# A change to a kernel

A Trainium2 kernel in Tile. Each change is traced through the code before it is run; then its result is given, and at the end why.

## The inputs

From the reference program:

~~~python
D_MODEL = 1024
BATCH = 1
SEQ = 1024
DEPTH = 2
GRID_W = 64
CTX_LEN = 256
HEAD_DIM = 64
ROPE_THETA = 10000.0
EPS = 1e-6
Q_BLOCK = 128
NEG_INF = -1e30
ATTN_SCALE = HEAD_DIM ** -0.5
A_HEADS = 8
A_KV_HEADS = 2
B_HEADS = 8
B_KV_HEADS = 2
B_WINDOW = 128
C_WIDTH = 512
C_CONV = 31
D_HEADS = 8
NA_KH = 8
NA_KW = 16
A_Q = A_HEADS * HEAD_DIM
A_KV = A_KV_HEADS * HEAD_DIM
B_Q = B_HEADS * HEAD_DIM
B_KV = B_KV_HEADS * HEAD_DIM
D_W = D_HEADS * HEAD_DIM
EVEN_WIDTHS = (A_Q, A_KV, A_KV, A_Q, B_Q, B_KV, B_KV, B_Q)
ODD_WIDTHS = (C_WIDTH, C_WIDTH, C_WIDTH, D_W, D_W, D_W, D_W)
EVEN_IN = sum(EVEN_WIDTHS)
ODD_IN = sum(ODD_WIDTHS)
EVEN_MIX = A_Q + B_Q
ODD_MIX = C_WIDTH + D_W
kernel_name = "hybrid_dit_ctx_prefix_attn_conv_natten"
_drawn_inputs = setup_inputs
def setup_inputs(seed: int = 0) -> dict:
    key = jax.random.key(seed)
    ks = jax.random.split(key, 24)
    n_even = (DEPTH + 1) // 2
    n_odd = DEPTH // 2
    f32 = jnp.float32
    def nrm(k, shape, scale):
        return jax.random.normal(k, shape, f32) * scale
    return {
        "x": nrm(ks[0], (BATCH, SEQ, D_MODEL), 1.0),
        "c": nrm(ks[1], (BATCH, D_MODEL), 1.0),
        "ctx": nrm(ks[2], (BATCH, CTX_LEN, D_MODEL), 1.0),
        "c_ctx": nrm(ks[3], (D_MODEL,), 1.0),
        "mod_w": nrm(ks[4], (DEPTH, D_MODEL, 3 * D_MODEL), 0.5 * D_MODEL ** -0.5),
        "mod_b": nrm(ks[5], (DEPTH, 3 * D_MODEL), 0.02),
        "norm_g": 1.0 + nrm(ks[6], (DEPTH, D_MODEL), 0.05),
        "ev_w_in": nrm(ks[7], (n_even, D_MODEL, EVEN_IN), D_MODEL ** -0.5),
        "ev_w_out": nrm(ks[8], (n_even, EVEN_MIX, D_MODEL), EVEN_MIX ** -0.5),
        "a_q_gain": 1.0 + nrm(ks[9], (n_even, HEAD_DIM), 0.05),
        "a_k_gain": 1.0 + nrm(ks[10], (n_even, HEAD_DIM), 0.05),
        "b_sink": nrm(ks[11], (n_even, B_HEADS), 0.5),
        "od_w_in": nrm(ks[12], (n_odd, D_MODEL, ODD_IN), D_MODEL ** -0.5),
        "od_w_out": nrm(ks[13], (n_odd, ODD_MIX, D_MODEL), ODD_MIX ** -0.5),
        "c_dw_w": nrm(ks[14], (n_odd, C_CONV, C_WIDTH), C_CONV ** -0.5),
        "c_dw_b": nrm(ks[15], (n_odd, C_WIDTH), 0.02),
        "c_ln_g": 1.0 + nrm(ks[16], (n_odd, C_WIDTH), 0.05),
        "c_ln_b": nrm(ks[17], (n_odd, C_WIDTH), 0.02),
        "d_rpb": nrm(ks[18], (n_odd, D_HEADS, 2 * NA_KH - 1, 2 * NA_KW - 1), 0.1),
        "final_g": 1.0 + nrm(ks[19], (D_MODEL,), 0.05),
    }
def setup_inputs(seed=0):
    import zlib
    import numpy as np
    out = dict(_drawn_inputs(seed))
    spreads = {}
    factors = {'ctx': 3.721,
     'mod_b': 5.993,
     'norm_g': 7.612,
     'a_q_gain': 8.0,
     'a_k_gain': 8.0,
     'b_sink': 8.0,
     'c_dw_b': 38.571,
     'c_ln_g': 23.102,
     'c_ln_b': 59.881,
     'd_rpb': 21.711}
    for name, (base, spread) in spreads.items():
        noise = np.random.default_rng([zlib.crc32(name.encode()), seed]).standard_normal(out[name].shape)
        drawn = base * np.exp(spread * noise) if base else spread * noise
        out[name] = __import__('jax').numpy.asarray(drawn.astype(out[name].dtype))
    for name, factor in factors.items():
        out[name] = (out[name] * factor).astype(out[name].dtype)
    return out
~~~

## The kernel

This version passes the check below. Parts that the changes do not touch are left out, as marked.

~~~python
import numpy as np
from contextlib import ExitStack
from itertools import chain
import concourse.bass as bass
import concourse.tile as tile
from concourse import mybir
from concourse._compat import with_exitstack
from concourse.masks import make_identity
F32 = mybir.dt.float32
F32R = mybir.dt.float32r
ALU = mybir.AluOpType
AF = mybir.ActivationFunctionType
# ... lines 13 to 15 left out
P = 128
DK = 8
# ... lines 18 to 20 left out
EPS = 1e-6
SCALE = 0.125
NEG = -1.0e30
CHUNKS = ((0, 256), (256, 512), (768, 512))
# ... lines 25 to 32 stand in the diff
ORDER = (2, 3, 0, 1)
QORD = (2, 3, 4, 0, 5, 6, 1, 7, 8, 9)
class Group:
    def __init__(self, **k):
        self.__dict__.update(k)
@with_exitstack
def tile_kernel(ctx: ExitStack, tc: tile.TileContext, a, out):
    nc = tc.nc
    VE, SC, GP, PE, SY = nc.vector, nc.scalar, nc.gpsimd, nc.tensor, nc.sync
    cp = ctx.enter_context(tc.tile_pool(name="cp", bufs=1, reuse_waits="tile"))
    bigp = ctx.enter_context(tc.tile_pool(name="bigp", bufs=5))
    dp = ctx.enter_context(tc.tile_pool(name="dp", bufs=1, space=DRAM))
    ps = ctx.enter_context(tc.tile_pool(name="ps", bufs=2, space=PSUM))
# ... lines 46 to 52 stand in the diff
            tag = ("pp", "mx")[turn[0] // 2 % 2]
        return ps.tile([P, 512], F32, tag=tag, name=name, bufs=BUFS[tag])
    uid = [0]
    def nm(s):
        uid[0] += 1
        return f"{s}_{uid[0]}"
    def dram(name, shape, dt=F32):
        return dp.tile(shape, dt, tag=name, name=name)
    def const(name, shape, eng=SY, pool=None):
        t = (pool or cp).tile(shape, F32, tag=name, name=name)
        eng.dma_start(t, a[name])
        return t
    cc = const("cc", [P, DK, 2])
# ... lines 66 to 77 left out
    SC.activation(cth, cc, AF.Tanh, scale=0.5)
    VE.scalar_tensor_tensor(cth, cth, 1.0, cc, op0=ALU.add, op1=ALU.mult)
    VE.tensor_scalar(csil, cth, 0.5, None, op0=ALU.mult)
    csr = cp.tile([P, DK, 4], F32R, tag="csr", name="csr")
    VE.tensor_copy(csr[:, :, 0:2], csil)
    VE.tensor_tensor(csr[:, :, 2:4], csil, csr[:, :, 0:2].bitcast(F32), op=ALU.subtract)
    modT = [cp.tile([P, 24, 2], F32, tag=f"modT{l}", name=f"modT{l}") for l in range(2)]
    gs = [cp.tile([P, DK, 2], F32, tag=f"gs{l}", name=f"gs{l}") for l in range(2)]
    def mod_half(pool, l, part, j):
        pb = bank("pp", nm("pm"))
        c0 = part * 1024 + j * 512
        for d2 in range(4):
            k = (part * 8 + j * 4 + d2) % 3
            w = kvp.tile([P, NTOK], F32, tag=("KA", "KB", "VH")[k], name=nm("mw"))
# ... lines 92 to 97 left out
        SC.copy(row, pb[0:2, :])
# ... lines 99 to 103 left out
        dst = modT[l][:, o : o + 4, :]
        VE.tensor_tensor(dst, trv, modb[:, l, o : o + 4, None].broadcast_to([P, 4, 2]), op=ALU.add)
        if part == 1:
            VE.scalar_tensor_tensor(gs[l][:, j * 4 : j * 4 + 4, :], dst, 1.0,
                                    normg[:, l, j * 4 : j * 4 + 4, None].broadcast_to([P, 4, 2]),
                                    op0=ALU.add, op1=ALU.mult)
    def mod_half_v(pool, l, part, j, conds):
        c0 = part * 1024 + j * 512
        accs = [pool.tile([P, 512], F32, tag="macc", name=nm("macc"), bufs=2) for _ in conds]
        pre = []
        for dk in range(DK):
            if solo[0] and dk % 2 == 0:
                mk[0] = (mk[0] + 1) % 3
                w2 = kvp.tile([P, NTOK], F32, tag=("KA", "KB", "VH")[mk[0]], name=nm("mw"))[:, 0:1024]
                w2 = w2.rearrange("p (d n) -> p d n", d=2)
                SY.dma_start(w2, a["mod_w"][l, dk * P : (dk + 2) * P, c0 : c0 + 512].rearrange("(d p) n -> p d n", d=2))
# ... lines 120 to 125 stand in the diff
            for q, t in zip(conds, accs):
                if dk == 0:
                    VE.tensor_scalar(t, w, csil[:, dk, q : q + 1], None, op0=ALU.mult)
                else:
                    VE.scalar_tensor_tensor(t, w, csil[:, dk, q : q + 1], t, op0=ALU.mult, op1=ALU.add)
# ... lines 131 to 133 left out
        for n_, (q, t) in enumerate(zip(conds, accs)):
            if solo[0]:
                th = kvp.tile([P, 512], F32R, tag="QH", name=nm("mh"), bufs=3)
                tl = kvp.tile([P, 512], F32R, tag="QL", name=nm("ml"), bufs=3)
            else:
                th = a0.tile([P, 512], F32R, tag="ph", name=nm("mh"), bufs=LOOK0 + 1)
                tl = a0.tile([P, 512], F32R, tag="pl", name=nm("ml"), bufs=LOOK0 + 1)
            split(t, th, tl, "s", "g")
# ... lines 142 to 146 left out
            VE.tensor_tensor(modT[l][:, o : o + 4, q], tr[:, n_ * 8 : n_ * 8 + 8].rearrange("p (i c) -> p i c", c=2)[:, :, 0],
                             modb[:, l, o : o + 4], op=ALU.add)
            if part == 1:
                js = slice(j * 4, j * 4 + 4)
                VE.scalar_tensor_tensor(gs[l][:, js, q], modT[l][:, o : o + 4, q], 1.0, normg[:, l, js],
                                        op0=ALU.add, op1=ALU.mult)
        yield
    def newton_rsqrt(pool, v, n, tag):
        r = pool.tile([P, 16], F32, tag=tag + "r", name=nm("nr"), bufs=2)
        t = pool.tile([P, 16], F32, tag=tag + "t", name=nm("nt"), bufs=2)
        GP.tensor_tensor(r[:, :n], v, mhalf[:, :n], op=ALU.pow)
        VE.tensor_tensor(t[:, :n], r[:, :n], v, op=ALU.mult)
        VE.tensor_tensor(t[:, :n], t[:, :n], r[:, :n], op=ALU.mult)
# ... lines 160 to 162 left out
    def rstd_steps(pool, accs, n, tag, inv=1.0):
        nb = n // P
        tr = bank("tr", nm("trs"))
        for b in range(nb):
            for k, acc in enumerate(accs):
                PE.matmul(tr[:, 2 * b : 2 * b + 2], acc[:, b * P : (b + 1) * P], ones, start=(k == 0),
                          stop=(k == len(accs) - 1))
        v = pool.tile([P, 8], F32, tag="rbv", name=nm("rbv"), bufs=2)
        VE.tensor_scalar(v[:, :nb], tr[:, 0 : 2 * nb].rearrange("p (b two) -> p b two", two=2)[:, :, 0],
                         inv, EPS, op0=ALU.mult, op1=ALU.add)
        r = newton_rsqrt(pool, v[:, :nb], nb, "rb")
        yield
        yield
        bc = bank(tag, nm("bc"))
        for b in range(nb):
            PE.matmul(bc[:, b * P : (b + 1) * P], r[:, b : b + 1].broadcast_to([P, P]), ident, start=True, stop=True)
        return bc
    def run(gen):
        while True:
            try:
                next(gen)
            except StopIteration as e:
                return e.value
# ... lines 186 to 192 left out
    def Hs(h, part, tok, n, dk):
        c = 0 if tok < 256 else (1 if tok < 768 else 2)
        o = tok - CHUNKS[c][0]
        return h[c][part][:, dk, o : o + n]
    def split(src, hi, lo, heng="s", leng="g"):
        if heng == "s":
            SC.copy(hi, src)
        else:
            VE.tensor_copy(hi, src)
        (GP if leng == "g" else VE).tensor_tensor(lo, src, hi.bitcast(F32), op=ALU.subtract)
    def make_h(l, c, xs, bc, h):
        cond = 1 if c == 0 else 0
# ... lines 205 to 212 stand in the diff
        PE.matmul(o, ll, rh, start=False, stop=last)
    def load_w(pool, src, c0, nco, width, bufs, leng=lambda dk: "g", dks=range(DK), rb=3):
        wh, wl = {}, {}
        for dk in dks:
            raw = pool.tile([P, width], F32, tag="wr", name=nm("wr"), bufs=rb)
            SY.dma_start(raw[:, :nco], src[dk * P : (dk + 1) * P, c0 : c0 + nco])
            h = pool.tile([P, width], F32R, tag="wh", name=nm("wh"), bufs=bufs)
            lo = pool.tile([P, width], F32R, tag="wl", name=nm("wl"), bufs=bufs)
            split(raw[:, :nco], h[:, :nco], lo[:, :nco], "s", leng(dk))
            wh[dk] = h
            wl[dk] = lo
        return wh, wl
    def silu2(psrc, dst):
# ... lines 226 to 232 stand in the diff
        k_tiles(kvp)
    def v_tiles(VH, VL):
        GP.memset(VH[:, :, 64:128].bitcast(F32), 1.0)
        Vs.append((VH, VL))
    def k_tiles(pool):
        KA = pool.tile([P, NTOK], F32R, tag="KA", name=nm("KAt"))
        KB = pool.tile([P, NTOK], F32R, tag="KB", name=nm("KBt"))
        GP.memset(KB[64:68, :].bitcast(F32), 1.0)
# ... lines 241 to 250 left out
    def attn_prep(pool, g):
        QH = pool.tile([P, 512], F32R, tag="QH", name=nm("QH"), bufs=3)
        QL = pool.tile([P, 512], F32R, tag="QL", name=nm("QL"), bufs=3)
        g.QH, g.QL = QH, QL
        g.load_q(QH, QL)
        for _ in range(4):
            yield
        mp = pool.tile([P, 4, 4], F32, tag="mp", name=nm("mp"), bufs=2)
        yield from g.maxes(QH, mp)
        nr = 12 if g.sink is not None else 4
# ... lines 261 to 263 left out
        if g.sink is not None:
            sk1, sk8 = g.sink
            VE.tensor_tensor(m8, m8, sk8, op=ALU.max)
        VE.tensor_scalar(nmt[:, 0:4], m8, -1.0, None, op0=ALU.mult)
        if g.sink is not None:
            se = pool.tile([P, 4], F32, tag="se", name=nm("se"), bufs=2)
            VE.scalar_tensor_tensor(se, nmt[:, 0:4].bitcast(F32), SCALE, sk1, op0=ALU.mult, op1=ALU.add)
            SC.activation(se, se, AF.Exp)
            VE.tensor_copy(nmt[:, 4:8], se)
            VE.tensor_tensor(nmt[:, 8:12], se, nmt[:, 4:8].bitcast(F32), op=ALU.subtract)
        for _ in range(3):
            yield
        tr2 = bank("tr", nm("trn"))
# ... lines 277 to 283 stand in the diff
        pend = []
        cnt = [0]
        def flush():
            g, t, ph, pl = pend.pop(0)
            k, q0, n, _ = g.tiles[t]
            if t == 0:
                g.ov = bank("ov", nm("ov"))
                if g.load_v is not None:
# ... lines 292 to 297 left out
            PE.matmul(o, VH[:, k, :], pl[:, :n], start=False, stop=(last and g.sink is None))
            if last:
                if g.sink is not None:
                    PE.matmul(g.ov, g.skm(), g.QL[0:76, :], start=False, stop=True)
                r1 = pool.tile([P, 8, 32], F32, tag="r1", name=nm("r1"), bufs=1)
                r8 = pool.tile([P, 8], F32, tag="r8", name=nm("r8"), bufs=2)
                rb = pool.tile([P, 256], F32, tag="rb", name=nm("rb"), bufs=1)
# ... lines 305 to 308 left out
                VE.transpose(rb, r8[:, :, None].broadcast_to([P, 8, 32]))
                g.finish(g.ov, rb)
        for p in preps[:2]:
            for n_, _ in enumerate(p):
                if n_ % 2:
                    yield
        for gi, g in enumerate(groups):
# ... lines 316 to 320 left out
        for g, t in items:
# ... lines 322 to 325 left out
            st = bank("st", nm("st"))
# ... lines 327 to 353 left out
    def weave(main, nmain, fill, nfill, last=True):
        done = 0
        for k in range(nmain):
            next(main, None)
            while done * nmain < (k + 1) * nfill:
                next(fill, None)
                done += 1
        for _ in fill:
            pass
        if last:
            for _ in main:
                pass
# ... lines 366 to 376 left out
    a0 = a0x.enter_context(tc.tile_pool(name="a0", bufs=1, reuse_waits="tile"))
    sink = const("sink", [P, 8], SC, kvp)
    sink8 = kvp.tile([P, 8], F32, tag="sink8", name="sink8")
    VE.tensor_scalar(sink8, sink, 8.0, None, op0=ALU.mult)
    def load_kd(u):
        load_k(u, Kd[u][:, 0, :], Kd[u][:, 1, :])
    def group0(u, qb):
        isb = u >= 2
        def load_q(QH, QL):
            src = Qd[u][qb].rearrange("(e d) s a t -> d s e (a t)", e=2)
# ... lines 387 to 439 left out
        def finish(ov, rb):
            y = a0.tile([P, 2, P], F32, tag="y", name=nm("y"), bufs=1)
            for e in range(2):
                es = slice(e * 64, (e + 1) * 64)
                VE.tensor_tensor(y[es], den(ov[0:64, :], e), rb[es, :].rearrange("p (a q) -> p a q", a=2),
                                 op=ALU.mult)
            VE.scalar_tensor_tensor(y, y, 0.5, g.gt, op0=ALU.mult, op1=ALU.mult)
            fs, ts = slice(2 * u, 2 * u + 2), slice(qb * P, (qb + 1) * P)
            if u != ORDER[-1]:
                st_ = a0.tile([P, 2, 2, P], F32R, tag="ost", name=nm("ost"), bufs=2)
                split(y, st_[:, 0], st_[:, 1], "s", "v")
                for s_ in range(2):
                    SY.dma_start(Od[:, s_, fs, ts], st_[:, s_].bitcast(F32))
            else:
                c = 0 if qb < 2 else (1 if qb < 6 else 2)
                o = qb * P - CHUNKS[c][0]
                split(y, oh[c][0][:, fs, o : o + P], oh[c][1][:, fs, o : o + P], "s", "v")
# ... lines 457 to 460 left out
        g.prep = attn_prep(kvp, g)
        return g
    def attn0(u):
        load_kd(u)
        yield from attn_gen(a0, [group0(u, qb) for qb in QORD], 6, LOOK0)
    NSTEP = ((16, 168), (12, 84))
    with ExitStack() as p0x:
# ... lines 468 to 474 stand in the diff
            xraw = {}
            def load_x(c):
                t0, n = CHUNKS[c]
                if c == 2:
                    tags = ["pf"] * 2 + ["ph"] * 3 + ["pl"] * 3
                    xraw[c] = [a0.tile([P, n], F32, tag=t, name=nm("xr2"), bufs=2 if t == "pf" else LOOK0 + 1) for t in tags]
                else:
                    t = st0.tile([P, DK, n], F32, tag=f"xr{c}", name=f"xr{c}")
                    xraw[c] = [t[:, dk, :] for dk in range(DK)]
                    for d in range(0, DK, 4):
                        (SC, SY)[XQ].dma_start(t[:, d : d + 4, :],
                                     a["cT"][:, d : d + 4, :] if c == 0 else a["xT"][:, d : d + 4, 0:n])
                    return
                for dk in range(DK):
                    SC.dma_start(xraw[c][dk], a["xT"][:, dk, t0 - 256 : t0 - 256 + n])
            def norm_x(c):
                n = CHUNKS[c][1]
                acc = kvp.tile([P, 512], F32, tag="QH", name=nm("acc"), bufs=3)
                for dk in range(DK):
                    if dk == 0:
                        SC.activation(acc[:, :n], xraw[c][0], AF.Square)
                    else:
                        sq = kvp.tile([P, 512], F32, tag="QL", name=nm("sq"), bufs=3)
                        SC.activation(sq[:, :n], xraw[c][dk], AF.Square)
                        VE.tensor_tensor(acc[:, :n], acc[:, :n], sq[:, :n], op=ALU.add)
                return acc
            def norm_bc(c, acc):
                n = CHUNKS[c][1]
                return run(rstd_steps(st0, [acc], n, "st"))[:, :n]
            accs, bcs, mh = [], [], [(0, 0), (0, 1), (1, 0), (1, 1)]
            for ev in PLAN:
                if ev in "01":
                    load_x(int(ev))
                elif ev == "p":
                    SC.dma_start(modb, a["mod_b"])
                    SC.dma_start(normg, a["norm_g"])
                elif ev == "n":
                    accs.append(norm_x(len(accs)))
                elif ev == "w":
                    w0 = load_w0("ev_qkv", ORDER[0], 384)
                elif ev == "m":
                    mod_half(st0, 0, *mh.pop(0))
                elif ev == "b":
                    bcs.append(norm_bc(len(bcs), accs[len(bcs)]))
            load_x(2)
            for c in range(3):
                if c == 2:
                    bcs.append(norm_bc(2, norm_x(2)))
# ... lines 523 to 529 stand in the diff
        identr = a0.tile([P, P], F32R, tag="identr", name="identr")
        cst = a0.tile([P, 512], F32, tag="pf", name="cst", bufs=2)
        SY.dma_start(cst[:, 0:256], a["k_bt"].rearrange("p a b -> p (a b)"))
        SY.dma_start(cst[0:76, 256:384], a["k_sk"])
        VE.tensor_copy(bmt, cst[:, 0:256].rearrange("p (a b) -> p a b", a=2))
        VE.tensor_copy(sk, cst[0:76, 256:384])
        VE.tensor_copy(identr, ident)
        tails = []
        beat = [0]
        mark = [None]
# ... lines 540 to 546 stand in the diff
                        next(mods, None)
        gw = {}
        def load_g0(u):
            wh, wl = {}, {}
            for d2 in range(4):
                h_ = a0.tile([P, 2, 256], F32R, tag="ph", name=nm("gh"), bufs=LOOK0 + 1)
                l_ = a0.tile([P, 2, 256], F32R, tag="pl", name=nm("gl"), bufs=LOOK0 + 1)
                raw = a0.tile([P, 2, 256], F32, tag="pf", name=nm("gr"), bufs=2)
                SY.dma_start(raw, a["ev_g"][2 * d2 * P : (2 * d2 + 2) * P, u * 256 : (u + 1) * 256]
                             .rearrange("(d p) n -> p d n", d=2))
                split(raw, h_, l_)
# ... lines 558 to 568 stand in the diff
                    mm3(pp[:, :n], wh[dk][:, ms_], wl[dk][:, ms_], Hs(h, 0, t0, n, dk), Hs(h, 1, t0, n, dk),
                        dk == 0, dk == DK - 1)
                    if dk % 3 == 1:
                        tick()
                        yield
                sg = ap.tile([P, 640], F32, tag="rt2", name=nm("sg"), bufs=2)
                silu2(pp[:, :n], sg[:, :n])
                mark[0] = SY.dma_start(Gs[u][:, m, t0 : t0 + n], sg[:, :n])
                for _ in range(2):
                    if tails:
                        qk_tail(*tails.pop(0))
        def proj_qkv(u, w):
            wh, wl = w or load_w0("ev_qkv", u, 384)
            for jp in range(5):
                pc = ap.tile([P, 2, 384], F32, tag="pc", name=nm("pc"), bufs=3)
                for jj in range(2):
                    j = 2 * jp + jj
                    pp = bank("pp", nm("pq"))
                    for dk in range(DK):
                        mm3(pp[:, :384], Hs(h, 0, j * P, P, dk), Hs(h, 1, j * P, P, dk), wh[dk], wl[dk],
                            dk == 0, dk == DK - 1)
                        if dk % 3 == 1:
                            tick()
                            yield
                    SC.copy(pc[:, jj, :], pp[:, 0:384])
                    if len(tails) > 2:
                        qk_tail(*tails.pop(0))
                p5 = pc[:, :, 0:320].rearrange("p j (h d) -> p j h d", d=64)
                t2 = ap.tile([P, 2, 5, 64], F32, tag="rt2", name=nm("rt2"), bufs=2)
                if u < 2:
                    SC.activation(t2, p5, AF.Square)
                    ss = ap.tile([P, 16], F32, tag="ss", name=nm("ss"), bufs=2)
                    s10 = ss[:, 0:10].rearrange("p (j h) -> p j h", j=2)
                    VE.tensor_reduce(s10, t2, axis=AX.X, op=ALU.add)
                    VE.tensor_scalar(ss[:, 0:10], ss[:, 0:10], 1.0 / 64.0, EPS, op0=ALU.mult, op1=ALU.add)
# ... lines 604 to 610 stand in the diff
                GP.tensor_tensor(vs[:, 1], pc[:, :, 320:384], vs[:, 0].bitcast(F32), op=ALU.subtract)
                SY.dma_start(Vd[u][:, :, 2 * jp : 2 * jp + 2], vs.bitcast(F32))
                if jp > 0:
                    s4 = p5.rearrange("p j h (i two) -> p j h i two", two=2)
                    d4 = t2.rearrange("p j h (i two) -> p j h i two", two=2)
                    k4 = kcs[:, 1, 2 * jp - 2 : 2 * jp, :].rearrange("p j (i two) -> p j i two", two=2)
                    for e in range(2):
                        for jj in range(2):
                            VE.tensor_tensor(d4[:, jj, :, :, e], s4[:, jj, :, :, 1 - e],
                                             k4[:, jj, None, :, e].broadcast_to([P, 5, 32]), op=ALU.mult)
                    VE.tensor_tensor(p5, p5, kcs[:, 0, 2 * jp - 2 : 2 * jp, None, :].broadcast_to([P, 2, 5, 64]),
                                     op=ALU.mult)
                    GP.tensor_tensor(p5, p5, t2, op=ALU.add)
                for jj in range(2):
                    tails.append((u, 2 * jp + jj, pc[:, jj, :]))
        def qk_tail(u, j, pc):
# ... lines 627 to 630 left out
            split(tr[:, 0:384], qs[:, 0, :], qs[:, 1, :], "s", "v")
            SY.dma_start(Qd[u][j].rearrange("p a b t -> p a (b t)"), qs[:, :, 0:256].bitcast(F32))
            mark[0] = SY.dma_start(Kd[u][:, :, j * P : (j + 1) * P], qs[0:64, :, 256:384].bitcast(F32))
        def mod_steps():
            for part in (2,):
                for j in range(2):
                    yield from mod_half_v(ap, 0, part, j, (0, 1))
            for part in range(3):
# ... lines 639 to 660 stand in the diff
        early = [f for f in range(DK) if f // 2 != U1]
        final = [2 * U1, 2 * U1 + 1]
        x1 = []
        def load_oh():
            for c in range(3):
                t0, n = CHUNKS[c]
                oh[c] = new_h(c)
                for s_ in range(2):
                    for f0, f1 in ((0, final[0]), (final[1] + 1, DK)):
                        if f0 < f1:
                            SY.dma_start(oh[c][s_][:, f0:f1, :].bitcast(F32), Od[:, s_, f0:f1, t0 : t0 + n])
                            yield
            for c in range(3):
                t0, n = CHUNKS[c]
                x1.append(op_.tile([P, DK, n], F32, tag=f"x1_{c}", name=nm("x1"), bufs=1))
                SC.dma_start(x1[c], a["cT"] if c == 0 else a["xT"][:, :, t0 - 256 : t0 - 256 + n])
                yield
        WO = 8
        def out0(fs, e, c, wh, wl):
            n = CHUNKS[c][1]
            es = slice(e % 2 * P, (e % 2 + 1) * P)
            cond = 1 if c == 0 else 0
            pp = bank("pp", nm("po"))
            for f in fs:
                mm3(pp[:, :n], wh[f][:, es], wl[f][:, es], oh[c][0][:, f, :], oh[c][1][:, f, :], f == fs[0], f == fs[-1])
                if (f - fs[0]) % 3 == 1:
                    yield
            VE.scalar_tensor_tensor(x1[c][:, e, :], pp[:, :n], modT[0][:, 16 + e, cond : cond + 1], x1[c][:, e, :],
                                    op0=ALU.mult, op1=ALU.add)
        def out0_early():
            for e2 in range(4):
                w = load_w(op_, a["ev_wo"], e2 * 256, 256, 256, WO, dks=early)
# ... lines 693 to 722 stand in the diff
    fg = const("fg", [P, DK])
    Gc = dram("Gc", [P, 4, NLAT])
    Oc = dram("Oc", [P, 2, 4, NLAT])
    Uc = dram("Uc", [P, 4, NLAT])
# ... lines 727 to 731 left out
    with ExitStack() as l1x:
        wp = l1x.enter_context(tc.tile_pool(name="wp", bufs=1, reuse_waits="tile"))
        WB = 11
        lp = l1x.enter_context(tc.tile_pool(name="l1", bufs=1, reuse_waits="tile"))
        ident8 = lp.tile([P, P], F32R, tag="ident8", name="ident8")
        VE.tensor_scalar(ident8, ident, 8.0, None, op0=ALU.mult)
        def pair(name):
            return lp.tile([P, 2, 512], F32R, tag="pair", name=nm(name), bufs=4)
        def stage(name):
            turn[1] += 1
            if solo[0] and turn[1] % 2:
# ... lines 743 to 746 left out
        def proj1(wh, wl, m, c):
            t0, n = CHUNKS[c]
            pp = bank("pp", nm("p1"))
            es = slice(m * P, (m + 1) * P)
            for dk in range(DK):
                mm3(pp[:, :n], wh[dk][:, es], wl[dk][:, es], Hs(h1, 0, t0, n, dk), Hs(h1, 1, t0, n, dk),
# ... lines 753 to 760 left out
        def conv_proj(vp, i, U):
            GP.memset(U[:, 0:15], 0.0)
            GP.memset(U[:, NLAT + 15 : NLAT + 30], 0.0)
            for part, nco in ((0, 256), (256, 128)):
                wh, wl = load_w(wp, a["od_cv"], i * 384 + part, nco, 256, WB)
                for c in (1, 2):
                    t0, n = CHUNKS[c]
# ... lines 768 to 799 left out
        def ln_steps(vp, c):
# ... lines 801 to 815 left out
            for i in range(4):
# ... lines 817 to 819 left out
                else:
                    sq = vp.tile([P, 512], F32, tag="sql", name=nm("sql"), bufs=2)
# ... lines 822 to 825 left out
            bc = yield from rstd_steps(vp, [s1], 512, "st", 2.0)
            SC.copy(s2, bc)
            yield
            for i in range(4):
# ... lines 830 to 835 left out
                VE.scalar_tensor_tensor(uc[:, i], th, 1.0, uc[:, i], op0=ALU.add, op1=ALU.mult)
                VE.scalar_tensor_tensor(uc[:, i], uc[:, i], 0.25, gc, op0=ALU.mult, op1=ALU.mult)
                sp = pair("spo")
                split(uc[:, i], sp[:, 0], sp[:, 1], "s", "v")
                SY.dma_start(Oc[:, :, i, cs], sp.bitcast(F32))
                yield
        def d_proj(i):
            wh, wl = load_w(wp, a["od_d"], i * 512, 256, 256, WB)
            for m, dst in ((0, QD[i]), (1, KD[i])):
                for c in ((1, 2), (1, 2, 0))[m]:
                    t0, n = CHUNKS[c]
                    pp = yield from proj1(wh, wl, m, c)
                    sp = stage("sp")
                    split(pp[:, :n], sp[:, 0, :n], sp[:, 1, :n], "s", "v")
                    o = t0 - 256 if m == 0 else t0
                    SY.dma_start(dst[:, :, o : o + n], sp[:, :, :n].bitcast(F32))
            wh, wl = load_w(wp, a["od_d"], i * 512 + 256, 256, 256, WB)
            for c in (1, 2, 0):
                t0, n = CHUNKS[c]
                pp = yield from proj1(wh, wl, 0, c)
                vT = half("vT")
                SC.copy(vT[:, :n], pp[:, :n])
                if c > 0:
                    sg = half("sgd")
                    pp = yield from proj1(wh, wl, 1, c)
                    silu2(pp, sg)
                    SY.dma_start(GD[i][:, t0 - 256 : t0 - 256 + n], sg)
# ... lines 863 to 865 left out
                for j in range(n // P):
                    PE.transpose(tr[:, j * P : (j + 1) * P], vT[:, j * P : (j + 1) * P], ident)
                sp = stage("spv")
# ... lines 869 to 876 stand in the diff
                        yield
                    yield from conv_steps(vp, i, Us[i])
            bg = convs()
            for i in range(4):
                U = vp.tile([P, NLAT + 30], F32, tag="U", name=nm("U"), bufs=4)
                for _ in conv_proj(vp, i, U):
                    pump(2)
                Us.append(U)
            for _ in d_proj(0):
                pump(1)
            for _ in bg:
                pass
        with tc.tile_pool(name="ln", bufs=1, reuse_waits="tile") as vp:
            lnbh = vp.tile([P, 4], F32, tag="lnbh", name="lnbh")
            VE.tensor_scalar(lnbh, lnb, 0.5, None, op0=ALU.mult)
            ones5 = vp.tile([P, P], F32, tag="ones5", name="ones5")
            VE.memset(ones5, 1.0 / 512.0)
            def lns():
                for c in range(2):
                    yield from ln_steps(vp, c)
            bg = lns()
            for _ in d_proj(1):
                pump(1)
            for _ in bg:
                pass
        dpool = l1x.enter_context(tc.tile_pool(name="d1", bufs=1, reuse_waits="tile"))
        bm = dpool.tile([P, 14, P], F32, tag="bm", name="bm")
        GP.memset(bm[:, 12:14, :], 0.0)
# ... lines 905 to 925 left out
        def group1(hd, hf):
# ... lines 927 to 974 left out
            def bias(b, nb):
# ... lines 976 to 1040 left out
        solo[0] = False
        def out1_last(c):
            accs = [half("acc2") for _ in range(2)]
            for e in range(DK):
# ... lines 1045 to 1047 left out
                else:
                    sq = half("sq2")
# ... lines 1050 to 1052 left out
            bc = yield from rstd_steps(dpool, accs, 512, "pp")
            for e in range(DK):
                VE.scalar_tensor_tensor(x2[c][:, e, :], x2[c][:, e, :], fg[:, e : e + 1], bc, op0=ALU.mult, op1=ALU.mult)
                SY.dma_start(out[e * P : (e + 1) * P, c * 512 : (c + 1) * 512], x2[c][:, e, :])
                yield
        main = attn_gen(dpool, groups1, 3, LOOK1, {11: [], 12: [13, 14]})
        weave(main, 78, d_proj(2), 31, False)
        weave(main, 64, d_proj(3), 31, False)
        out1_alloc()
        weave(main, 64, out1_part(ocs, 0, range(4)), 32, False)
        for _ in range(2 * LOOK1 + 2):
            next(main)
        od_alloc()
        weave(main, 32, out1_part(od, 4, range(3)), 16, False)
        ws = [load_w(wp, a["od_wo"], e2 * 256, 256, 256, WB, lambda dk: "gv"[dk % 2], dks=[7]) for e2 in range(4)]
        weave(main, 32 - 2 * LOOK1 - 2, out1_last(0), 18)
        run(out1_last(1))
def _consts():
    f = np.float32
    t = np.arange(1024)
    row, col = (t // 64).astype(f), (t % 64).astype(f)
    freqs = (f(10000.0) ** (-np.arange(0, 32, 2).astype(f) / f(32))).astype(f)
    ang = np.concatenate([row[:, None] * freqs, col[:, None] * freqs], -1).astype(f)
# ... lines 1076 to 1079 left out
    k["k_cs"] = np.ascontiguousarray(
        np.stack([C.reshape(8, 128, 64), S.reshape(8, 128, 64)]).transpose(2, 0, 1, 3)).astype(f)
    q = np.arange(128)[:, None]
    kk = np.arange(128)[None, :]
    neg = f(NEG)
    z = np.zeros((128, 128), f)
    prev = np.where(kk >= q, f(0), neg)
# ... lines 1087 to 1093 stand in the diff
    return k
def _bias_index():
    cq = np.arange(64)
    start = np.clip(cq - 8, 0, 48)
# ... lines 1098 to 1118 left out
_INS = ["x", "c", "ctx", "c_ctx", "mod_w", "mod_b", "norm_g", "ev_w_in", "ev_w_out", "a_q_gain", "a_k_gain",
        "b_sink", "od_w_in", "od_w_out", "c_dw_w", "c_dw_b", "c_ln_g", "c_ln_b", "d_rpb", "final_g"]
def _layout(i):
# ... lines 1122 to 1133 left out
    for base in (0, 1280):
        for kv in range(2):
            cols += [np.arange(base + kv * 256, base + kv * 256 + 256),
                     np.arange(base + 512 + kv * 64, base + 512 + kv * 64 + 64),
                     np.arange(base + 640 + kv * 64, base + 640 + kv * 64 + 64)]
        gcols.append(np.arange(base + 768, base + 1280))
# ... lines 1140 to 1146 stand in the diff
    for k in range(4):
        cv += [np.arange(b + k * P, b + (k + 1) * P) for b in (0, 512, 1024)]
        dd += [np.arange(b + k * P, b + (k + 1) * P) for b in (1536, 2048, 2560, 3072)]
    d["od_cv"] = w[:, np.concatenate(cv)]
    d["od_d"] = w[:, np.concatenate(dd)]
    d["od_wo"] = i["od_w_out"][0]
    d["taps"] = i["c_dw_w"][0].T.reshape(4, P, 31).transpose(1, 0, 2)
# ... lines 1154 to 1161 left out
def kernel(**inputs):
    import concourse.bacc as _bacc
    from concourse.bass_utils import run_bass_kernel_spmd as _run
    nc = _bacc.Bacc("TRN2", target_bir_lowering=False, num_devices=1)
    arrays, args = {}, {}
    for name, v in _layout(inputs).items():
        arrays[f"in_{name}_dram"] = v
        args[name] = nc.dram_tensor(f"in_{name}_dram", v.shape, mybir.dt.from_np(v.dtype), kind="ExternalInput").ap()
    out = nc.dram_tensor("out_0_dram", (1024, 1024), F32, kind="ExternalOutput").ap()
    with tile.TileContext(nc, schedule_with_timeline_sim=True, trace_sim=True) as tc:
        tile_kernel(tc, args, out)
    r = _run(nc, [arrays], core_ids=[0])
    return np.ascontiguousarray(r.results[0]["out_0_dram"].T)[None]
~~~

## The check

Each version is built for the chip and then run in the instruction-level simulator with its race detector on. The run must end, and the outputs must be finite and agree with the reference within bounds. A version can fail by a data race, a semaphore race, a deadlock, NaN or inf, wrong values, a read of memory that it has not written, or a refusal by the build. The simulator fills memory that was never written with NaN and refuses most reads of bytes that still belong to an earlier tile. Tile gives a tile its slot at its first write; tiles of one tag take their slots in the order in which the code first writes them, while other ready work may be reordered; a deadlock over slots is found when the kernel is built.

## Change 1, to the kernel above

~~~diff
--- before.py
+++ after.py
@@ -25,8 +25,14 @@
 NA_LO = (0, 0, 0, 0, 2, 3, 4, 5)
 NA_HI = (3, 4, 5, 6, 8, 8, 8, 8)
 LOOK0, LOOK1 = 3, 2
-MWB = 1
-TICK0, TICK1 = 1, 3
+MWB, WRB = 2, 3
+GB = 2
+NFILL = (39, 39, 30 + 3 * GB)
+GL = 24
+HV = "vgvvgvvg"
+O1 = (16, 100, 48, 12)
+TICK0, TICK1 = 1, 4
+PACE = True
 PLAN = "01pnnwmmbmbm"
 XQ = 0
 MSP = "ffffffff"
@@ -46,7 +52,7 @@
     BUFS = {"pp": 2, "mx": 2, "st": 2, "ov": 1, "tr": 1}
     solo = [True]
     turn = [0, 0]
-    mk = [0]
+    mk, hold = [0], [0]
     def bank(tag, name):
         if tag == "pp" and solo[0]:
             turn[0] += 1
@@ -120,6 +126,7 @@
                 pre = [w2[:, 0, :], w2[:, 1, :]]
             if pre:
                 w = pre.pop(0)
+                hold[0] = len(pre)
             else:
                 w = pool.tile([P, 512], F32, tag="mw", name=nm("mw"), bufs=MWB)
                 SY.dma_start(w, a["mod_w"][l, dk * P : (dk + 1) * P, c0 : c0 + 512])
@@ -205,8 +212,13 @@
         for dk in range(DK):
             x = xs(dk)
             VE.scalar_tensor_tensor(x, x, gs[l][:, dk, cond : cond + 1], bc, op0=ALU.mult, op1=ALU.mult)
-            SC.activation(x, x, AF.Identity, bias=modT[l][:, dk, cond : cond + 1])
-            split(x, h[0][:, dk, :], h[1][:, dk, :], "s", "gv"[dk % 2])
+            shift = modT[l][:, dk, cond : cond + 1]
+            if HV[dk] == "v":
+                SC.activation(h[0][:, dk, :], x, AF.Identity, bias=shift)
+                VE.scalar_tensor_tensor(h[1][:, dk, :], x, shift, h[0][:, dk, :].bitcast(F32), op0=ALU.add, op1=ALU.subtract)
+            else:
+                SC.activation(x, x, AF.Identity, bias=shift)
+                split(x, h[0][:, dk, :], h[1][:, dk, :])
     def mm3(o, lh, ll, rh, rl, first, last):
         PE.matmul(o, lh, rh, start=first, stop=False)
         PE.matmul(o, lh, rl, start=False, stop=False)
@@ -226,7 +238,7 @@
         SC.activation(dst, psrc, AF.Tanh, scale=0.5)
         VE.scalar_tensor_tensor(dst, dst, 1.0, psrc, op0=ALU.add, op1=ALU.mult)
     kvp = ctx.enter_context(tc.tile_pool(name="kvp", bufs=1, reuse_waits="tile"))
-    bd = const("k_bd", [12, 512], SC, kvp)
+    bd = const("k_bd", [12, 4], SC, kvp)
     Ks, Vs = [], []
     def kv_tiles():
         v_tiles(kvp.tile([P, 10, P], F32R, tag="VH", name="VHt"), kvp.tile([P, 10, 64], F32R, tag="VL", name="VLt"))
@@ -277,7 +289,7 @@
         PE.transpose(tr2[0:nr, 0:P], nmt[:, 0:nr].bitcast(F32), ident)
         VE.tensor_tensor(QL[64 : 64 + nr, :].rearrange("p (h q) -> p h q", h=4),
                          tr2[0:nr, None, 0:P].broadcast_to([nr, 4, P]),
-                         bd[0:nr, :].rearrange("p (h q) -> p h q", h=4), op=ALU.mult)
+                         bd[0:nr, :, None].broadcast_to([nr, 4, P]), op=ALU.mult)
     def attn_gen(pool, groups, vshare, look, nexts=None):
         preps = [g.prep for g in groups]
         items = [(g, t) for g in groups for t in range(len(g.tiles))]
@@ -468,7 +480,7 @@
         w0p = p0x.enter_context(tc.tile_pool(name="w0p", bufs=1, reuse_waits="tile"))
         W0B = 8
         def load_w0(src, u, n):
-            return load_w(w0p, a[src], u * n, n, 384, W0B, rb=2)
+            return load_w(w0p, a[src], u * n, n, 384, W0B, rb=WRB)
         with tc.tile_pool(name="st0", bufs=1, reuse_waits="tile") as st0:
             for c in range(3):
                 h[c] = new_h(c)
@@ -523,7 +535,7 @@
                 make_h(0, c, lambda dk, c=c: xraw[c][dk], bcs[c], h[c])
         ap = p0x.enter_context(tc.tile_pool(name="p0", bufs=1, reuse_waits="tile"))
         kcs = const("k_cs", [P, 2, 8, 64], SY, ap)
-        gain = const("gain", [P, 320], SY, ap)
+        gain = const("gain", [P, 128], SY, ap)
         bmask = const("k_bm", [P, 384], SY, a0)
         bmt = a0.tile([P, 2, P], F32R, tag="bmt", name="bmt")
         sk = a0.tile([76, P], F32R, tag="sk", name="sk")
@@ -540,7 +552,7 @@
         def tick():
             beat[0] += 1
             if beat[0] % (TICK0 if solo[0] else TICK1) == 0:
-                if mark[0] is None or solo[0]:
+                if mark[0] is None or solo[0] or not PACE:
                     next(mods, None)
                 else:
                     with tc.issue_after(mark[0].ins):
@@ -558,11 +570,12 @@
                 for d in range(2):
                     wh[2 * d2 + d], wl[2 * d2 + d] = h_[:, d, :], l_[:, d, :]
             return wh, wl
-        def proj_gate(u, m):
-            if m == 0:
+        def proj_gate(u, ms):
+            if u not in gw:
                 gw[u] = load_g0(u) if u == ORDER[0] else load_w0("ev_g", u, 256)
             wh, wl = gw[u]
-            for c, (t0, n) in enumerate(CHUNKS):
+            for m, c in ms:
+                t0, n = CHUNKS[c]
                 pp = bank("pp", nm("pg"))
                 for dk in range(DK):
                     ms_ = slice(m * P, (m + 1) * P)
@@ -604,7 +617,7 @@
                     r = newton_rsqrt(ap, ss[:, 0:10], 10, "sr")
                     for i in range(10):
                         q5 = p5[:, i // 5, i % 5, :]
-                        VE.scalar_tensor_tensor(q5, q5, r[:, i : i + 1], gain[:, i % 5 * 64 : (i % 5 + 1) * 64],
+                        VE.scalar_tensor_tensor(q5, q5, r[:, i : i + 1], gain[:, i % 5 // 4 * 64 : i % 5 // 4 * 64 + 64],
                                                 op0=ALU.mult, op1=ALU.mult)
                 vs = ap.tile([P, 2, 2, 64], F32R, tag="vs", name=nm("vs"), bufs=2)
                 SC.copy(vs[:, 0], pc[:, :, 320:384])
@@ -639,22 +652,30 @@
                 for j in range(2):
                     yield from mod_half_v(ap, 1, part, j, (0, 1) if part < 2 else (0,))
         mods = mod_steps()
-        def fill0(u, w=None):
-            yield from proj_qkv(u, w)
-            yield from proj_gate(u, 0)
-        for _ in fill0(ORDER[0], w0):
+        def gblocks(k):
+            if k == 3:
+                blocks = [(m, c) for c in range(3) for m in range(2)]
+                return blocks[:GB], blocks[GB:]
+            return [(0, c) for c in range(3)], [(1, c) for c in range(3)]
+        def fill0(k, w=None):
+            yield from proj_qkv(ORDER[k], w)
+            yield from proj_gate(ORDER[k], gblocks(k)[0])
+        for _ in fill0(0, w0):
             pass
         solo[0] = False
+        while hold[0]:
+            next(mods)
         kv_tiles()
         for k in range(4):
             u = ORDER[k]
             main = attn0(u)
             n0, n1 = NSTEP[u // 2]
-            weave(main, n0, proj_gate(u, 1), 9, False)
             if k < 3:
-                weave(main, n1, fill0(ORDER[k + 1]), 39)
-        for _ in mods:
-            pass
+                weave(main, n0, proj_gate(u, gblocks(k)[1]), 9, False)
+                weave(main, n1, fill0(k + 1), NFILL[k])
+            else:
+                weave(main, GL, proj_gate(u, gblocks(k)[1]), 18 - 3 * GB, False)
+        print("INFOmods left", sum(1 for _ in mods))
     h1 = [None] * 3
     with tc.tile_pool(name="o0", bufs=1, reuse_waits="tile") as op_:
         U1 = ORDER[-1]
@@ -693,30 +714,38 @@
                 for e in (2 * e2, 2 * e2 + 1):
                     for c in range(3):
                         yield from out0(early, e, c, *w)
-        weave(main, 30, load_oh(), 15, False)
-        weave(main, NSTEP[U1 // 2][1] - 30, out0_early(), 72)
-        solo[0] = True
-        ws = [load_w(op_, a["ev_wo"], e2 * 256, 256, 256, WO, lambda dk: "gv"[dk % 2], dks=final) for e2 in range(4)]
-        for c in (1, 2, 0):
+        accs = {}
+        def final_proj(c):
             t0, n = CHUNKS[c]
-            accs = [kvp.tile([P, 512], F32, tag="QH", name=nm("acc1"), bufs=3)[:, :n] for _ in range(2)]
+            pool, tag, bufs = (a0, "ost", 2) if c == 1 else (kvp, "QH" if c else "QL", 3)
+            accs[c] = [pool.tile([P, 512], F32, tag=tag, name=nm("acc1"), bufs=bufs)[:, :n] for _ in range(2)]
             for e in range(DK):
-                for _ in out0(final, e, c, *ws[e // 2]):
-                    pass
+                yield from out0(final, e, c, *ws[e // 2])
                 if c > 0:
                     SY.dma_start(X1[:, e, t0 - 256 : t0 - 256 + n], x1[c][:, e, :])
                 if e < 2:
-                    SC.activation(accs[e], x1[c][:, e, :], AF.Square)
+                    SC.activation(accs[c][e], x1[c][:, e, :], AF.Square)
                 else:
                     sq = kvp.tile([P, 512], F32, tag="QL", name=nm("sq1"), bufs=3)
                     SC.activation(sq[:, :n], x1[c][:, e, :], AF.Square)
                     k = e % 2 if e < 7 else 0
-                    (GP if k else VE).tensor_tensor(accs[k], accs[k], sq[:, :n], op=ALU.add)
-            bc = run(rstd_steps(op_, accs, n, "st"))
+                    (GP if k else VE).tensor_tensor(accs[c][k], accs[c][k], sq[:, :n], op=ALU.add)
+        def norm_h(c):
+            n = CHUNKS[c][1]
+            bc = run(rstd_steps(op_, accs[c], n, "st"))
             h1[c] = new_h(c)
             make_h(1, c, lambda dk: x1[c][:, dk, :], bc[:, :n], h1[c])
+        weave(main, O1[0], load_oh(), 15, False)
+        weave(main, O1[1], out0_early(), O1[2], False)
+        ws = [load_w(op_, a["ev_wo"], e2 * 256, 256, 256, WO, lambda dk: "gv"[dk % 2], dks=final) for e2 in range(4)]
+        weave(main, sum(NSTEP[U1 // 2]) - GL - O1[0] - O1[1], final_proj(1), O1[3])
+        solo[0] = True
+        norm_h(1)
+        run(final_proj(2))
+        norm_h(2)
+        run(final_proj(0))
+        norm_h(0)
     a0x.close()
-    taps = const("taps", [P, 4, 31])
     dwb = const("dwb", [P, 4])
     lng = const("lng", [P, 4])
     lnb = const("lnb", [P, 4])
@@ -869,8 +898,8 @@
                 split(tr[:, :n], sp[:, 0, :n], sp[:, 1, :n], "s", "v")
                 SY.dma_start(VD[i].rearrange("p s j d -> p s (j d)")[:, :, t0 : t0 + n], sp[:, :, :n].bitcast(F32))
         with tc.tile_pool(name="cv", bufs=1, reuse_waits="tile") as vp:
+            taps = const("taps", [P, 4, 31], SY, vp)
             Us = []
-            steps = []
             def convs():
                 for i in range(4):
                     while len(Us) <= i:
@@ -1087,7 +1116,7 @@
     nxt = np.where(kk <= q, f(0), neg)
     k["k_bm"] = np.concatenate([prev, z, nxt], 1).astype(f)
     k["k_bt"] = np.ascontiguousarray(np.stack([prev.T, nxt.T], 1)).astype(f)
-    k["k_bd"] = (np.arange(12)[:, None] % 4 == np.arange(512)[None, :] // 128).astype(f)
+    k["k_bd"] = (np.arange(12)[:, None] % 4 == np.arange(4)[None, :]).astype(f)
     sk = np.zeros((76, 128), f)
     sk[68:76, 64:] = 1
     k["k_sk"] = sk
@@ -1140,7 +1169,7 @@
     d["ev_qkv"] = w[:, np.concatenate(cols)]
     d["ev_g"] = w[:, np.concatenate(gcols)]
     d["ev_wo"] = i["ev_w_out"][0]
-    d["gain"] = np.tile(np.concatenate([np.tile(i["a_q_gain"][0], 4), i["a_k_gain"][0]]), (P, 1))
+    d["gain"] = np.tile(np.concatenate([i["a_q_gain"][0], i["a_k_gain"][0]]), (P, 1))
     d["sink"] = np.tile(i["b_sink"][0][[0, 2, 1, 3, 4, 6, 5, 7]], (P, 1))
     w = i["od_w_in"][0]
     cv, dd = [], []
~~~

### Trace

**Step 1, inventory in diff order.**
- Constants: `MWB` 1→2, `WRB=3`, `GB`, `NFILL`, `GL`, `HV`, `O1`, `TICK1` 3→4, `PACE`.
- `hold` counter beside `mk`, set from `len(pre)` in `mod_half_v`.
- `make_h`: the "v" columns write hi straight from the activation, and lo by one VectorE op.
- `bd` becomes [12,4] with a broadcast, and `k_bd` is 4 wide.
- `load_w0`: tag "wr" goes from 2 to 3 slots.
- `gain` is 128 wide, with a new index and new host data.
- `tick`: adds `not PACE`.
- `proj_gate(u, ms)` takes a block list. `gblocks`, `fill0(k)` and the weave counts are new.
- Layer-0 output: `final_proj`, `norm_h`, accumulators in tags "ost", "QH" and "QL"; part of it runs beside attention.
- `taps` moves from `cp` to pool "cv".

**Step 2, mods and `hold`.** In solo an even `dk` loads two rows into KA/KB/VH, pops one, and leaves `hold[0]=1`. Could `kv_tiles()` claim those tags with the second half unread? `while hold[0]: next(mods)` resumes with solo False. The next `dk` is odd, `if pre` pops, and `len(pre)` is 0. The loop ends after one such trip, before `kv_tiles()`.

**Step 3, `make_h`.** hi = round(x+shift) as F32R, and lo = (x+shift) − hi in fp32. ACTIVATE with scale 1 gives the same fp32 sum. The operands are SBUF tensors and a [P,1] scalar, legal on VectorE. x is no longer shifted in place for "v", so is x needed later? `x1` goes to `X1` before `norm_h`, and nothing printed reads it afterwards. "g" covers dk 1, 4, 7 and keeps the old path.

**Step 4, `bd` and `gain`.** Old column c of row r was (r%4 == c//128). `bd[0:nr, :, None].broadcast_to([nr,4,P])` gives the same value at (h,q). The gain index `i % 5 // 4 * 64` is 0 for i%5 = 0..3 and 64 for 4. The host row is now q gain then k gain, 128 wide, so the values are equal.

**Step 5, tails and gate blocks.** Does `GB=2` leave K tails unwritten before `load_kd(1)`? In `proj_qkv` the list holds 2 after jp 0 and 4 after jp 1; later pairs pop 2 and add 2, so 4 remain. Each gate block pops 2, so two blocks pop all 4. `weave(..., NFILL[2])` drains the fill first, so the `Kd` and `Qd` writes are emitted before k=3. Yields: 30+6=36 = `NFILL[2]`; the second part is 4 blocks × 3 = 12 = 18−6.

**Step 6, gate reads at k=3.** The blocks are (0,0),(1,0), then (0,1),(1,1),(0,2),(1,2). NSTEP for this unit is 16+168. Ten groups with 84 tiles at two yields each fit 168, so the first 16 are prep (inferred from the counts). Fill runs every second main step. Block (1,1) is stored on resume 7, after main step 13; chunk 2 is complete after step 24, while group 0 (qb 2, chunk 1) is still on its early tiles. The first chunk-2 group is sixth in `QORD`. The line that loads `g.gt` is left out. The old code stored block (1,1) after main step 11, so only a load in a very narrow place would differ.

**Step 7, `oh` before `finish`.** Could `finish` index `oh[1]` before `new_h(1)`? `load_oh` starts after step 24. With 15 fills over 16 steps, the fifth resume comes after step 29 and allocates `oh[1]`; the ninth comes after step 33 for `oh[2]`. Group 0 has 10 tiles and flush lags by 3, so its finish lies near step 40. By then the tile exists. `h` has its last emitted reader in the gate weave before this.

**Step 8, main step total.** 24+16+100+44 = 184, and the last weave has `last=True`, so main is drained before `solo[0] = True` and before any `norm_h` takes "tr" or "st". `out0_early` has 72 yields against 48, and the rest is drained by `for _ in fill`.

**Step 9, `final_proj(1)` beside attention.** It reads the final features of chunk 1, qb 2..5. `QORD` places qb 5 fifth: tiles end at item 42, finish near item 45. `final_proj(1)` begins near item 62, so those writes precede it. Its accumulators use "ost": two slots, 512 words each, untouched because this unit's `finish` takes the `oh` branch.

**Step 10, tag "QL".** Three slots; attention may hold those of qb 7, 8 and 9. The first `sq` comes at e=2, on resume 4 of 12 over 44 steps, near step 152, item 68. The score matmuls of qb 7 ended at item 63, so one slot is free. Each `sq` is read at once, and no attention step waits on `accs`. No cycle results. Chunk 0 holds two QL accumulators with one slot left for `sq`, which suffices once main is drained. Chunk 2 uses two of three QH slots.

**Step 11, weights.** The early loads take 6 of 8 wh/wl slots per e2; `ws` holds 8, all allocated after the last early reader. Its slots stay live through `final_proj(0)`. `load_g0` keeps four ph/pl slots, and a mod ending during the k=0 gate weave waits for them; the gate matmuls need neither that mod nor its "tr" bank. The leftover mods are drained by `sum(1 for _ in mods)` before `ap` closes.

**Step 12, `accs` and `taps` names.** `accs = {}` rebinds the outer name after the st0 use is over. `taps` is still a local of `tile_kernel`, bound before `conv_proj` and `convs` run. Its use lines are left out.

**Step 13, space.** In the p0 phase: wr +1536, mw +2048 = +3584 B. Saved: bd 2048−16, gain 768, taps 496 = 3296 B. Net about +288 B. The total cannot be formed, since several tiles are left out. The st0 phase shrinks, and cv gains 496 while kvp loses 2032.

**Step 14, weighing.** No certain fault follows from the printed lines. The riskiest new access is `final_proj(1)` reading `oh[1]` and borrowing "QL" during attention; the `QORD` position of qb 5 and the three QL slots close it. What remains is a small space growth in p0 and the unseen gate load. A pass is expected.

Verdict before the run: it passes the check (chance of passing: 82 in 100).

### Result

The version passed the check.

## Why change 1 passed

A near version produced NaN or inf:

~~~text
NonfiniteError: K1_139 has 32768 nan elements, 40%
~~~

From that version to this one (the hunks that bear on the fault; 11 others are left out):

~~~diff
--- before.py
+++ after.py
@@ -26,9 +26,10 @@
 NA_HI = (3, 4, 5, 6, 8, 8, 8, 8)
 LOOK0, LOOK1 = 3, 2
-MWB = 1
-NFILL = (39, 39, 30)
-GL = 30
+MWB, WRB = 2, 3
+GB = 2
+NFILL = (39, 39, 30 + 3 * GB)
+GL = 24
 HV = "vgvvgvvg"
-O1 = (24,90,48,8)
+O1 = (16, 100, 48, 12)
 TICK0, TICK1 = 1, 4
 PACE = True
@@ -654,5 +655,6 @@
         def gblocks(k):
             if k == 3:
-                return [], [(m, c) for c in range(3) for m in range(2)]
+                blocks = [(m, c) for c in range(3) for m in range(2)]
+                return blocks[:GB], blocks[GB:]
             return [(0, c) for c in range(3)], [(1, c) for c in range(3)]
         def fill0(k, w=None):
~~~

The easiest place to break is the last unit's K. For k=2 the fill projects unit `ORDER[3]` = 1. `proj_qkv` pops a tail only when `len(tails) > 2`, so it ends with four pending, j = 6 to 9. Their `Kd[u]` and `Qd[u]` stores exist only once something calls `qk_tail`. Here `return blocks[:GB], blocks[GB:]` with `GB = 2` puts two gate blocks in the fill. Each pops two tails, so all four stores are emitted before `attn0` calls `load_kd(1)`.

The near version returned `[]` as the first list, so the fill popped none of them, and `load_kd(1)` was emitted ahead of the four stores. Four tails of 128 columns over 64 rows are 4 × 128 × 64 = 32768 elements, and 64 × 1280 = 81920, of which that is 40%. Both figures equal the message. `K1_139` is therefore likely unit 1's K read through one of the two halves; the message does not name the pair.

The deciding rule is that Tile tracks dependencies in the order in which the code emits accesses, so a read emitted ahead of its write gets no dependency on it. The check's rule that unwritten memory holds NaN makes it visible. In the kernel before the change, `proj_gate(u, 0)` ran three blocks, up to six pops, in the fill.

The trace in hindsight. The forecast was right. Step 5 decided it: it asked whether `GB=2` leaves K tails unwritten before `load_kd(1)`, counted four pending, and closed it with two blocks popping two each. That is the near version's fault. One detail of step 3 is false: the "g" columns do not all keep the old path. The old call passed `"gv"[dk % 2]`, so for dk 1 and 7 the low-part subtraction ran on VectorE. `split(x, h[0][:, dk, :], h[1][:, dk, :])` now puts it on GpSimd. Only dk 4 is unchanged, and the formula is the same for all three, so the forecast does not turn on it. Recounts agree: 30+6=36 yields, 24+16+100+44=184 steps, 72 early yields, +288 B net. Left-out lines carry the two yields per tile, the `g.gt` load, the yields inside `mod_half_v` and the uses of `taps`. The pass settles, for the simulator, the open doubts on space and on the gate load; nothing about a chip was run.

To carry over. When work is moved out of a generator that also drains a pending list, recount the entries left when the next reader of their output is emitted. Here each gate block's two pops were what stored the last four K tiles.
